# A change to a kernel

A Trainium2 kernel in raw Bass. Each change is traced through the code before it is run; then its result is given, and at the end why.

## The inputs

From the reference program:

~~~python
D_MODEL = 2048
BATCH = 1
SEQ = 256
DEPTH = 1
MIX_WIDTH = D_MODEL
HEAD_DIM = 128
ATTN_WIDTH = MIX_WIDTH // 2
ATTN_HEADS = ATTN_WIDTH // HEAD_DIM
POOL_WIDTH = MIX_WIDTH - ATTN_WIDTH
POOL_WINDOWS = (2, 4, 8, 16)
POOL_GROUPS = len(POOL_WINDOWS)
POOL_GROUP_WIDTH = POOL_WIDTH // POOL_GROUPS
IN_WIDTH = 3 * ATTN_WIDTH + POOL_WIDTH
MOBA_BLOCK = 256
MOBA_TOPK = 3
Q_CHUNK = 64
REL_BUCKETS = 32
REL_MAX_DIST = 1024
D_FF = 256 * ((8 * D_MODEL // 3 + 255) // 256)
CONV_WIDTH = 3
EPS = 1e-6
NEG = -1e30
DEPTH_2 = 2
N_META = 16
GRID_W = 64
EPS_2 = 1e-5
N_EVEN = (DEPTH_2 + 1) // 2
N_ODD = DEPTH_2 // 2
SSD_HEAD_DIM = 64
SSD_WIDTH = D_MODEL
SSD_HEADS = SSD_WIDTH // SSD_HEAD_DIM
SSD_GROUPS = 8
SSD_STATE = 128
SSD_GN = SSD_GROUPS * SSD_STATE
SSD_CONV = 5
SSD_CONV_CH = SSD_WIDTH + 2 * SSD_GN
CHUNK = 128
CONV_WIDTH_2 = D_MODEL
CONV_KERNEL = 31
IN_E = sum(IN_E_SIZES)
OUT_E = SSD_WIDTH + CONV_WIDTH_2
NA_HEAD_DIM = 64
NA_WIDTH = D_MODEL
NA_KH = 8
NA_KW = 16
def setup_inputs(seed=0):
    out = dict(first_inputs(seed))
    for name, value in second_inputs(seed + 1).items():
        if name != "x":
            out[name + "_2"] = value
    return out
def setup_inputs(seed=0):
    import zlib
    import numpy as np
    out = dict(_drawn_inputs(seed))
    spreads = {}
    factors = {'attn_norm_g': 3.832,
     'q_norm_g': 8.0,
     'k_norm_g': 8.0,
     'ffn_norm_g': 3.633,
     'conv_b': 7.642,
     'e_norm_g_2': 3.909,
     'e_conv_b_2': 3.938,
     'e_ssd_norm_g_2': 6.029,
     'e_dw_b_2': 8.0,
     'e_ln_g_2': 8.0,
     'e_ln_b_2': 8.0,
     'o_norm_g_2': 8.0,
     'o_rpb_2': 8.0,
     'final_norm_g_2': 22.183,
     'e_D_2': 64.0}
    for name, (base, spread) in spreads.items():
        noise = np.random.default_rng([zlib.crc32(name.encode()), seed]).standard_normal(out[name].shape)
        drawn = base * np.exp(spread * noise) if base else spread * noise
        out[name] = __import__('jax').numpy.asarray(drawn.astype(out[name].dtype))
    for name, factor in factors.items():
        out[name] = (out[name] * factor).astype(out[name].dtype)
    return out
~~~

## The kernel

This version passes the check below. Parts that the changes do not touch are left out, as marked.

~~~python
from contextlib import ExitStack
import concourse.bass as bass
import numpy as np
from concourse import mybir
P = 128
D = 2048
KT = D // P
META = 16
SEQ = 256
TOK = META + SEQ
HEADS = 8
FF = 5632
# ... lines 13 to 25 left out
NK, NR, NC, NS = 176, 88, 40, 44
# ... lines 27 to 34 left out
ADD, SUB, MUL, MAX = ALU.add, ALU.subtract, ALU.mult, ALU.max
PHASES = {
# ... lines 37 to 59 left out
SEGS = ((P, 0, 272), (P, 272, 144), (16, 416, 16))
FROM = ((0, P, 2 * P), (0, 0, 0))
BLOCKS = ((0, P, 2 * P), (TOK - P, TOK - 2 * P, 0))
DW = 432
class Slot:
    def __init__(self, phase, i, j, k, pair, add):
        self.phase, self.i, self.j, self.k, self.pair, self.add = phase, i, j, k, pair, add
    def at(self, per, extra):
        n = per * self.add + extra
        return self.pair * (2 * per) + n if not isinstance(self.pair, int) else 2 * per * self.pair + n
    def shifted(self, n):
        return Slot(self.phase, self.i, self.j + 12 * n, self.k + 6 * n, self.pair, self.add + n)
def slots(pair):
    return [Slot("ssd", pair, 12 * n, 6 * n, pair, n) for n in range(2)]
SLOT6, SLOT7 = Slot("ssd6", 0, 0, 0, 0, 6), Slot("ssd7", 0, 0, 0, 0, 7)
def program(nc, io):
    ctx = ExitStack()
    with ctx:
        base = 16512
        arena = [base]
        def at(name, cols, dtype=F32, offset=None):
            size = 2 if dtype == BF16 else 4
            shape, n = [P, cols], cols * size
            if offset is None:
                offset = arena[0]
                arena[0] += -(-n // 32) * 32
            return nc.alloc_sbuf_tensor_at(name, shape, dtype, offset=offset)
        raw = [at(f"raw{s}", CW) for s in range(RING)]
        whi = [at(f"whi{s}", CW, F32R) for s in range(RING)]
        wlo = [at(f"wlo{s}", CW, F32R) for s in range(RING)]
        x = at("x", KT * TOK)
        xhl = at("xhl", 2 * KT * XW, F32R)
        gaps = nc.alloc_sbuf_tensor_at("gaps", [P, KT * XW], F32, offset=arena[0] - 2 * KT * XW * 4)
        xh, xl = xhl[:, LINE:KT * XW], xhl[:, KT * XW + LINE:2 * KT * XW]
        LINES = 2 * LINE
        t2 = xhl[:, LINES:LINES + 2 * KT * SEQ]
        T0 = 3 * LINE
        th, tl = xhl[:, T0:T0 + KT * SEQ], xhl[:, T0 + KT * SEQ:T0 + 2 * KT * SEQ]
        Y = arena[0]
        arena[0] = Y + 2 * FT * SEQ * 4 + 256
        V0 = arena[0]
        vec = at("vec", NKEPT)
        ident = at("ident", P)
        ones = at("ones", P)
        tri = at("tri", 2 * DW, BF16)
        rs = [at("rs0", TOK)]
        S0 = arena[0]
        sq = at("sq", 2 * TOK)
        acc = at("acc", TOK)
        nv = at("nv", TOK)
        nt = at("nt", TOK)
        eps = at("eps", 2)
        U = arena[0]
        fhl = at("fhl", LINES + 2 * FT * SEQ, F32R, Y)
        f2 = fhl[:, LINES:LINES + 2 * FT * SEQ]
        ug = at("ug", SEQ + 2, F32, U)
        uv = at("uv", SEQ + 2, F32, U + 1056)
        cg = at("cg", SEQ, F32, S0)
        cv = at("cv", SEQ, F32, S0 + TOK * 4)
        a = Y + 32 * SEQ * 4 + LINES * 4
        b = a + 28288
        praw = at("praw", 8 * TOK, F32, a)
        pa = at("pa", 8 * TOK, F32, a + 8704)
        pb = at("pb", 6 * TOK, F32, a + 2 * 8704)
        poolw = [at("poolw0", 4 * SEQ, F32, a + 23936), at("poolw1", 4 * SEQ, F32, b + 24576)]
        corr = at("corr", 64, F32, a + 28032)
        btab = at("btab", HEADS * 384, F32, b)
        onehot = at("onehot", 384, F32, a + 8704)
        browt = at("browt", 384, F32, a + 2 * 8704)
        qk = at("qk", 512, F32, b + 12288)
        qkn = at("qkn", 512, F32, b + 14336)
        sqq = at("sqq", 512, F32, b + 16384)
        vq = at("vq", 512, F32, b + 18432)
        nq = at("nq", 512, F32, b + 20480)
        vt = at("vt", SEQ, F32, b + 22528)
        vr = at("vr", 2 * P, F32, b + 23552)
        xsq = [at(f"xsq{n}", 8 * TOK, F32, Y + n * 8704) for n in range(2)]
        sc = at("sc", 384, F32, U)
        pts = at("pts", 384, F32, S0)
        sm = at("sm", 8, F32, U + 1536)
        yah = at("yah", KT * TOK, F32R, Y)
        yal = at("yal", KT * TOK, F32R, Y + 17408)
        Y3 = Y + 34816 + KT * XW * 4
        zb = at("zb", KT * XW, F32, Y + 34816)
        uc = at("uc", KT * XW, F32, Y3)
        ybh = at("ybh", KT * XW, F32R, Y3)
# ... lines 146 to 152 stand in the diff
        eb = [at(f"eb{n}", 2 * DW, F32, s0 + 28672 + n * 3456) for n in range(2)]
        xr = [at(f"xr{n}", 3 * SEQ, F32, s0 + 35584 + n * 3072) for n in range(2)]
        cbm = [at(f"cbm{n}", DW, F32, s0 + 41728 + n * 1728) for n in range(2)]
        ez = [at(f"ez{n}", TOK, F32, s0 + 45184 + n * 1088) for n in range(2)]
        dtx = at("dtx", TOK, F32, s0 + 47360)
        dta = at("dta", TOK, F32, s0 + 48448)
        dtb = at("dtb", TOK, F32, s0 + 49536)
        dtc = at("dtc", TOK, F32, s0 + 50624)
        pad5 = [at(f"pad5{n}", TOK + 4, F32, (s0 + 51712, s0 + 52832, s0 + 54016, V0 + -(-VECS["ffn_conv"][0] // 8) * 32)[n]) for n in range(4)]
        ea = at("ea", 8, F32, s0 + 53952)
        acs = at("acs", TOK, F32, U)
        dtr = at("dtr", 3 * 64, F32, U + 1088)
        acsr = at("acsr", 3 * 64, F32, U + 1088 + 768)
        za = [nv, nt]
        gt = at("gt", TOK, F32, w)
        vt2 = at("vt2", TOK, F32, w + 1088)
        zt = at("zt", TOK, F32, w + 2176)
        c31 = at("c31", TOK, F32, w + 3264)
        u31 = at("u31", TOK + 30, F32, w + 4352)
        lsum = at("lsum", TOK, F32, w + 5568)
        lacc = at("lacc", TOK, F32, w + 6656)
        ars = at("ars", TOK, F32, w + 7744)
        lt = [at(f"lt{n}", TOK, F32, w + 8832 + n * 1088) for n in range(2)]
        lsq = at("lsq", 2 * TOK, F32, w + 11008)
        ohl = at("ohl", LINES + 2 * KT * SEQ, F32R, Y)
        o2 = ohl[:, LINES:LINES + 2 * KT * SEQ]
        n0 = Y + 34816
        cmask = at("cmask", 4 * 2 * NC, F32, w + 13184)
        btr = at("btr", 2 * 192, F32, n0)
        btm = at("btm", 4 * NK, F32, n0 + 3072)
        qt = at("qt", SEQ, F32, n0 + 6144)
        kt_ = at("kt", 4 * 72, F32, n0 + 7168)
        nvt = at("nvt", 2 * NK, F32, n0 + 1536)
        nz = at("nz", SEQ, F32, n0 + 9344)
        nzs = at("nzs", SEQ, F32, n0 + 10368)
        nvr = at("nvr", 4 * P, F32, n0 + 11392)
        nsc = [at(f"nsc{n}", NK, F32, n0 + (13440, 14144, 36864, 37568)[n]) for n in range(4)]
        nps = [at(f"nps{n}", 2 * SEQ, F32, n0 + (15104, 38272)[n]) for n in range(2)]
        nst = at("nst", 12, F32, n0 + 18176)
        nez = at("nez", SEQ, F32, n0 + 18240)
        no = at("no", SEQ, F32, n0 + 19264)
        result = at("result", KT * SEQ, F32, n0 + 20480)
        brow = nc.dram_tensor("bias_row", (HEADS, 384), F32, kind="Internal").ap()
        brows = nc.dram_tensor("bias_rows", (P, HEADS * 384), F32, kind="Internal").ap()
        arows = nc.dram_tensor("decay_rows", (64, TOK), F32, kind="Internal").ap()
        nrows = nc.dram_tensor("rpb_rows", (2 * NPAIR, 7, 64 * P), F32, kind="Internal").ap()
        bank = [ctx.enter_context(nc.psum_tensor(f"bank{n}", [P, 512], F32)) for n in range(8)]
        tapped, peg, pez, psum_l = ([bank[3][:, 0:TOK], bank[4][:, 0:TOK]], bank[5][:, 0:TOK],
                                    bank[6][:, 0:TOK], bank[7][:, 0:TOK])
        pin_bank = [bank[n] for n in (0, 1, 7, 3, 4, 5, 0, 1)]
        four = (bank[1], bank[0], bank[4], bank[5])
        mean, lrs, squares = bank[3][:, 0:TOK], bank[7][:, 0:TOK], bank[7][:, 0:TOK]
        le = [bank[6][:, 0:TOK], bank[3][:, 0:TOK]]
        sems = {}
        def sem(name):
            if name not in sems:
                sems[name] = ctx.enter_context(nc.semaphore(name))
            return sems[name]
        for s_ in range(RING):
            sem(f"raw_in{s_}")
        def chunk(phase, i, j):
            return i * PHASES[phase][1] + (first(phase, 1) + j)
        def turn(phase, i, j):
            return i * (PHASES[phase][1] // RING) + (first(phase, 1) + j) // RING
        def tile(phase, i, k):
            return i * PHASES[phase][2] + (first(phase, 2) + k)
        def pbank(phase, k):
            return bank[(first(phase, 2) + k) % 2]
        def wait_chunk_done(eng, phase, i, j):
            eng.wait_ge(sem("chunk_done"), chunk(phase, i, j) + (1 + RING))
        def wait_lo(eng, phase, i, j):
            eng.wait_ge(sem("lo_done"), chunk(phase, i, j) + (1 + RING))
        class Chain:
            def __init__(self, eng, name):
                self.eng, self.sem, self.base = eng, sem(name), 0
                self.begin()
            def begin(self, i=0, per=0, start=0):
                self.i, self.per, self.start, self.k = i, per, start, 0
            def mark(self, ins):
                ins.then_inc(self.sem, 1)
# ... lines 233 to 257 left out
        def vcol(name, k=0, i=0, per=0, rows=P):
            o = VECS[name][0] + k
            if isinstance(i, int):
                return vec[0:rows, o + per * i:o + per * i + 1]
            return vec[0:rows, bass.ds(i * per + o, 1)]
        def ncol(t, k, i, per, rows=P):
            if isinstance(i, int):
                return t[0:rows, k + per * i:k + per * i + 1]
            return t[0:rows, bass.ds(i * per + k, 1)]
        ALL_FROM, ALL_TO = turn("xbc", 0, 0) + 1, turn("outb", 0, 0) + 1
        block = ctx.enter_context(nc.Block())
        def vslot(name, S, per, extra):
            return vcol(name, per * S.add + extra, S.pair, 2 * per)
        @block.sync
        def _(sp):
# ... lines 273 to 279 left out
            def stream(phase, weights, tiles, per_tile, width=CW, first_tile=0, between=()):
                n, chunks, _ = PHASES[phase]
# ... lines 282 to 328 left out
            for n, half in enumerate((1, 0)):
# ... lines 330 to 356 left out
            with sp.Fori(0, NPAIR) as i:
# ... lines 358 to 361 left out
                for h in range(2):
                    for r in range(4):
                        rows = nrows[bass.ds(i * 2 + h, 1), 3 - r:7 - r, 55:55 + 32 * (P - 1)]
                        rows = rows.rearrange("a r (c n) -> c (a r) n", n=P - 1)[:, :, 0:48]
                        sp.dma_start(btr[32 * r:32 * r + 32, 192 * h:192 * h + 192].rearrange(
                            "c (r n) -> c r n", r=4), rows).then_inc(sem("btr_in"), 16)
                for j in range(4, 8):
                    load("na", i, j, io["w_na"], 4, j // 2, (j % 2) * CW, CW)
            for n, (tile_, half) in enumerate(((0, 0), (1, 0), (2, 0), (0, 1), (1, 1), (2, 1), (3, 0), (3, 1))):
# ... lines 371 to 374 left out
            for n, (lo_, hi_) in enumerate(STORES):
# ... lines 376 to 380 left out
        def _(pool):
# ... lines 382 to 410 left out
            def mixed(g, src, shift):
                w_ = 2 << g
# ... lines 413 to 415 left out
                for n in (2 * g, 2 * g + 1):
                    mean_ = p3(src, n, n + 1, META, TOK, shift)
                    behind_chunk()
                    gch.mark(G.tensor_scalar(mean_, mean_, 1.0 / w_, None, MUL))
# ... lines 420 to 441 left out
            def clamp(g, k):
# ... lines 443 to 445 left out
                for h in range(2):
                    for n, (rows, o, w_) in enumerate(SEGS):
                        c, t0 = n * 64 + 4 * g + 2 * k + h, h * TOK + FROM[0][n]
                        ins = G.tensor_scalar(ef[k][0:rows, h * DW + o:h * DW + o + w_], bc[2 * k][0:rows, t0:t0 + w_],
                                              acsr[0:rows, c:c + 1], 0.0, SUB, ALU.min)
# ... lines 451 to 456 left out
            for n in range(2):
                for h in range(2):
                    G.memset(ef[n][:, h * DW + 416:h * DW + 432], 0.0)
                    G.memset(eb[n][:, h * DW + 416:h * DW + 432], 0.0)
# ... lines 461 to 503 left out
            for h in range(2):
                for b_ in range(2):
                    ins = G.memset(by_row(btm, (2 * h + b_) * NK, (0, NC)[b_], 4), 0.0)
            ins.then_inc(sem("meta_ready"), 1)
            pool.wait_ge(sem("meta_ready"), 1)
            with pool.Fori(0, NPAIR) as i:
                pool.wait_ge(sem("btr_in"), i * 128 + 128)
                pool.wait_ge(sem("btm_free"), i + 1)
                for h in range(2):
                    raw_ = btr[:, 192 * h:192 * h + 192].rearrange("p (r n) -> p r n", r=4)
                    for b_ in range(2):
                        m_ = cmask[:, 4 * NC * b_:4 * NC * (b_ + 1)].rearrange("p (r n) -> p r n", r=4)
                        from_ = raw_[:, :, (8, 0)[b_]:(8, 0)[b_] + NC]
                        ins = G.tensor_tensor(by_row(btm, (2 * h + b_) * NK, (4, 0)[b_], NC), from_, m_, ADD)
                    ins.then_inc(sem("btr_free"), 1)
        @block.scalar
        def _(act):
# ... lines 521 to 553 left out
            def residual(phase, ph):
                def body(i, last=False, begun=False):
                    for j in range(PHASES[phase][1]):
                        if not (last and j >= PHASES[phase][1] - LEAD) and not (begun and j == 0):
# ... lines 558 to 565 left out
                if phase == "naout":
                    with act.Fori(2, 7) as i:
                        body(i)
                    body(7, last=True)
# ... lines 570 to 682 left out
            def up(i, last=False):
# ... lines 684 to 700 left out
                if last:
# ... lines 702 to 708 left out
            up(43, last=True)
# ... lines 710 to 718 left out
            A.activation(ea[0:64, 0:1], vcol("a_log", rows=64), ACT.Exp)
# ... lines 720 to 726 left out
            def silu_x(S, q):
                act.wait_ge(sem("c5_ready"), S.at(4, 4 + q + 1))
                gate(cx[(S.add + 1) % 2][q][:, :], c5[q][:, :], ACT.Silu, "cx_ready")
            def relu(S, k):
# ... lines 731 to 733 left out
                for h in range(2):
                    for n, (rows, o, w_) in enumerate(SEGS):
                        t0 = h * TOK + FROM[1][n]
                        ins = A.activation(eb[k][0:rows, h * DW + o:h * DW + o + w_], bc[2 * k + 1][0:rows, t0:t0 + w_],
                                           ACT.Relu, scale=-1.0,
                                           bias=ncol(acsr, n * 64 + 32 + 2 * k + h + 4 * S.add, S.pair, 8, rows))
                ins.then_inc(sem("folded"), 1)
            def exps(S, v):
# ... lines 742 to 745 left out
                A.activation(e_[0:16, :, 416:DW], e_[0:16, :, 416:DW], ACT.Exp,
# ... lines 747 to 832 left out
            for n, S in enumerate(slots(0)):
# ... lines 834 to 936 left out
        def _(pe):
            T = nc.tensor
# ... lines 939 to 942 left out
            def product(phase, i, j, k, mh, ml, kts, width, off, n, start, stop, to=None, done=True):
# ... lines 944 to 948 left out
                for n_, kt in enumerate(kts):
                    r, o = kt % (4 if phase == "dt" else 8), kt * width + off
                    wh, wl = whi[s][:, r * P:r * P + P], wlo[s][:, r * P:r * P + P]
                    head, last = start and n_ == 0, stop and n_ == len(kts) - 1
# ... lines 953 to 955 left out
                    T.matmul(to_, wh, xh_, start=head, stop=False)
                    T.matmul(to_, wh, xl_, start=False, stop=False)
                    ins = T.matmul(to_, wl, xh_, start=False, stop=last)
                if done:
                    ins.then_inc(sem("chunk_done"), 1)
            def joined(phase, i, j, k, m2, kts, start, stop, to=None, done=True):
# ... lines 962 to 965 left out
                for n_, kt in enumerate(kts):
                    r, o = kt % 8, 2 * kt * SEQ
                    wh, wl = whi[s][:, r * P:r * P + P], wlo[s][:, r * P:r * P + P]
                    head, last = start and n_ == 0, stop and n_ == len(kts) - 1
                    both_, high_ = by_lines(m2[:, o:o + 2 * SEQ]), by_lines(m2[:, o:o + SEQ])
                    T.matmul(by_lines(pb_[:, :]), wh, both_, start=head, stop=False)
                    ins = T.matmul(by_lines(pb_[:, 0:SEQ]), wl, high_, start=False, stop=last)
# ... lines 973 to 982 left out
            def norm(n, cols=TOK):
                T.matmul(bank[2][:, 0:cols], ones[:, :], acc[:, 0:cols], start=True,
# ... lines 985 to 989 left out
            for kt in range(8):
                pe.wait_ge(sem("xs_ready"), kt + 1)
                if kt < 2:
                    wh, wl = whi[0][:, kt * P:kt * P + P], wlo[0][:, kt * P:kt * P + P]
                    o = kt * SEQ
                    T.matmul(bank[0][:, 0:SEQ], wh, th[:, o:o + SEQ], start=kt == 0, stop=False)
                    T.matmul(bank[0][:, 0:SEQ], wh, tl[:, o:o + SEQ], start=False, stop=False)
                    T.matmul(bank[0][:, 0:SEQ], wl, th[:, o:o + SEQ], start=False, stop=False)
# ... lines 998 to 1006 left out
            T.matmul(bank[6][0:HEADS, 0:384], vec[0:33, o_:o_ + HEADS], onehot[0:33, :], start=True,
# ... lines 1008 to 1019 left out
            def scores(h):
                pe.wait_ge(sem("qkn_ready"), h)
                T.matmul(bank[3][:, 0:P], qkn[:, 0:P], qkn[:, SEQ:SEQ + P], start=True, stop=False)
                T.matmul(bank[3][:, P:384], qkn[:, P:SEQ], qkn[:, SEQ:2 * SEQ], start=False,
                         stop=True).then_inc(sem("scores_done"), 1)
            def turn_probs(h):
                pe.wait_ge(sem("p_ready"), h)
                for n in range(3):
                    ins = T.transpose(bank[5][:, n * P:n * P + P],
                                      sc[:, (0, P, 2 * P)[n]:(0, P, 2 * P)[n] + P], ident[:, :])
                ins.then_inc(sem("pt_done"), 1)
            def values(h):
                pe.wait_ge(sem("pts_ready"), h)
                pe.wait_ge(sem("vr_ready"), h)
                T.matmul(bank[4][:, 0:SEQ], vr[:, 0:P], pts[:, 0:SEQ], start=True, stop=False)
                T.matmul(bank[4][:, P:SEQ], vr[:, P:2 * P], pts[:, SEQ:384], start=False,
                         stop=True).then_inc(sem("pv_done"), 1)
            def turn_values(h, i, k):
                pe.wait_ge(sem("bank_free"), tile("qkv", i, k) + 3)
                for n in range(2):
                    ins = T.transpose(bank[6][:, n * P:n * P + P], vt[:, n * P:n * P + P], ident[:, :])
                ins.then_inc(sem("vtr_done"), 1)
            def pooling(g):
# ... lines 1043 to 1045 left out
                for half in range(2):
                    for kc in range(2):
                        o = (g % 2 * 2 + kc) * SEQ + half * P
                        m = (2 * g + kc) * TOK + META
                        ins = T.matmul(bank[7][:, half * SEQ:half * SEQ + SEQ], poolw[g // 2][:, o:o + P],
                                       praw[:, m:m + SEQ], start=kc == 0, stop=kc == 1)
                ins.then_inc(sem("pool_mm"), 1)
            def qkv(i, before=True, pooled=False):
                for j in range(12):
# ... lines 1055 to 1061 left out
                    if jj == 4:
                        pe.wait_ge(sem("sqq_ready"), i * 2 + (m + 1))
                        T.matmul(bank[2][:, :], ones[:, :], sqq[:, :], start=True,
                                 stop=True).then_inc(sem("ssq_done"), 1)
                        if attn:
                            turn_probs(i * 2 + m)
                    if jj == 5 and attn:
                        values(i * 2 + m)
                    if pooled and jj in (0, 3):
                        pooling(2 * m + jj // 3)
            qkv(0, False)
            with pe.Fori(1, 3) as i:
                qkv(i)
            pe.wait_ge(sem("poolw_in"), 32)
            qkv(3, pooled=True)
            def mixing(n, part, kts, out=None, start=False, stop=False, done=True):
                joined("mix", part, n, n % 2, f2, kts, start, stop, out, done)
            pe.wait_ge(sem("pool_free"), 4)
            pe.wait_ge(sem("bank_free"), tile("mix", 0, 0) + 1)
            mixing(0, 0, range(8, 16), start=True)
            turn_values(8, 3, 5)
            pe.wait_ge(sem("bank_free"), tile("mix", 0, 1) + 1)
            mixing(1, 0, range(8, 16), start=True)
            scores(8)
            pe.wait_ge(sem("vq_ready"), 8)
            mixing(2, 0, range(8, 16), bank[2], start=True)
            mixing(3, 0, range(8, 16), bank[7], start=True)
            turn_probs(8)
            pe.wait_ge(sem("y_ready"), 7)
            mixing(0, 1, range(7), done=False)
            values(8)
            mixing(1, 1, range(7), done=False)
            pe.wait_ge(sem("y_ready"), 8)
            mixing(0, 1, (7,), stop=True)
            mixing(1, 1, (7,), stop=True)
            mixing(2, 1, range(8), bank[2], stop=True)
            mixing(3, 1, range(8), bank[7], stop=True)
            for j in range(4):
                if j % 2 == 0:
                    pe.wait_ge(sem("bank_free"), tile("mix", 2, j // 2) - 1)
                joined("mix", 2, j, j // 2, f2, ktiles(j), j % 2 == 0, j % 2 == 1)
            with pe.Fori(3, 8) as i:
                for j in range(4):
                    if j % 2 == 0:
                        pe.wait_ge(sem("bank_free"), tile("mix", i, j // 2) + 1)
                    joined("mix", i, j, j // 2, f2, ktiles(j), j % 2 == 0, j % 2 == 1)
            pe.wait_ge(sem("xs_ready"), 16 + 8)
            stream_up(0, 0)
            pe.wait_ge(sem("xs_ready"), 16 + 16)
            stream_up(0, 1)
            pe.wait_ge(sem("acc_done"), 2 + 32)
            norm(1)
            stream_up(0, 2)
            stream_up(0, 3)
            with pe.Fori(1, 44) as i:
                for j in range(4):
                    stream_up(i, j)
            def down(i):
                for j in range(12):
                    kts = ktiles(j, 6, FT)
                    pe.wait_ge(sem("f_ready"), kts[-1] + 1)
                    joined("down", i, j, j // 6, f2, kts, j % 6 == 0, j % 6 == 5)
            with pe.Fori(0, 8) as i:
                down(i)
            for j in range(4):
                pe.wait_ge(sem("xs_ready"), 32 + 4 * (j + 1))
                if j == 3:
                    pe.wait_ge(sem("acc_done"), 2 + 48)
                    norm(2)
                product("dt", 0, j, 0, xh, xl, ktiles(j, 4, 16, 4), XW, 0, TOK, j == 0, j == 3)
            pe.sem_inc(sem("y_done"), 2)
            for j in range(8):
                stream_x("xbc", 0, j)
            pe.wait_ge(sem("acs_ready"), 1)
            for d in range(2):
                for n, from_ in enumerate(BLOCKS[d]):
                    o = (3 * d + n) * 64
                    T.transpose(bank[3][0:BK[n], o:o + 64], dtx[0:64, from_:from_ + BK[n]], ident[0:64, 0:64])
                    ins = T.transpose(bank[4][0:BK[n], o:o + 64], acs[0:64, from_:from_ + BK[n]],
                                      ident[0:64, 0:64])
# ... lines 1142 to 1153 stand in the diff
                pe.wait_ge(sem("masked"), S.at(1, 1))
                for d in range(2):
                    for k in range(2):
                        x_ = cx[S.add % 2][2 + k]
                        for n in range(2):
                            T.transpose(bank[4 + d][:, n * SEQ + k * P:n * SEQ + k * P + P],
                                        x_[:, BLOCKS[d][n]:BLOCKS[d][n] + P], ident[:, :])
                        o = d * SEQ + k * P
                        ins = T.transpose(bank[6][0:16, o:o + P], x_[:, BLOCKS[d][2]:BLOCKS[d][2] + 16],
                                          ident[:, :])
                ins.then_inc(sem("xt_done"), 1)
            def outputs(S, v):
                k, d = divmod(v, 2)
                if k == 0:
                    pe.wait_ge(sem("xr_ready"), S.at(2, d + 1))
                pe.wait_ge(sem("m_ready"), S.at(4, v + 2))
                e_ = (ef, eb)[d][k]
                for n, (_, o, w_) in enumerate(SEGS):
                    for h in range(2):
                        c, t0 = n * SEQ + k * P + 64 * h, FROM[d][n]
                        ins = T.matmul(bank[2 + k][64 * h:64 * h + 64, t0:t0 + w_], xr[d][:, c:c + 64],
                                       e_[:, h * DW + o:h * DW + o + w_], start=d == 0 and n == 0,
                                       stop=d == 1 and n == 2)
                ins.then_inc(sem("y_done"), 1)
            def slot(S, begin=False, end=False):
                def chunk_(j):
                    stream_x(S.phase, S.i, S.j + j)
                chunk_(0)
                chunk_(1)
                if begin:
                    similarity(S)
                chunk_(2)
                if begin:
                    chunk_(3)
                    pe.wait_ge(sem("dtr_ready"), 1)
                turning(S)
                if not begin:
                    chunk_(3)
                if end:
                    for k in range(2):
                        outputs(S, 2 * k)
                        outputs(S, 2 * k + 1)
                        stream_x("glu", 0, k)
                    return
                chunk_(4)
                chunk_(5)
                chunk_(6)
                if begin:
                    chunk_(7)
                for v in range(4):
                    outputs(S, v)
                if not begin:
                    chunk_(7)
                chunk_(8)
                chunk_(9)
                similarity(S.shifted(1))
                chunk_(10)
                chunk_(11)
            for n, S in enumerate(slots(0)):
                slot(S, begin=n == 0)
            with pe.Fori(1, 3) as i:
                for S in slots(i):
                    slot(S)
            slot(SLOT6)
            slot(SLOT7, end=True)
            for j in range(2, 12):
                stream_x("glu", 0, j)
            with pe.Fori(1, 8) as i:
                for j in range(12):
                    stream_x("glu", i, j)
            pe.wait_ge(sem("acc_done"), 2 + 64)
            norm(3)
            pe.wait_ge(sem("ya_ready"), 16)
            def outa(i, begin=False, spread=False):
                for j in range(8):
                    k = j // 2
                    if j % 2 == 0:
                        if not begin:
                            pe.wait_ge(sem("bank_free"), tile("outa", i, k) - 1)
                        elif k < 2:
# ... lines 1234 to 1236 left out
                    if begin and j == 3:
                        pe.wait_ge(sem("lsum_ready"), 1)
                        T.matmul(mean, ones[:, :], lsum[:, :], start=True,
                                 stop=True).then_inc(sem("mean_done"), 1)
                    if spread and j == 3:
                        pe.wait_ge(sem("lacc_ready"), 1)
                        T.matmul(bank[2][:, 0:TOK], ones[:, :], lacc[:, :], start=True,
# ... lines 1244 to 1253 left out
            def nscores(i):
                pe.wait_ge(sem("bank_free"), tile("na", i, 0) + 2)
                for b_ in range(2):
                    for h in range(2):
                        keys = kt_[64 * h:64 * h + 64, :].rearrange("p (r n) -> p r n", r=4)[:, :, 28 * b_:28 * b_ + NS]
                        out = bank[3 + 2 * b_ + h][:, 0:NK].rearrange("p (r n) -> p r n", r=4)
                        T.matmul(out, qt[64 * h:64 * h + 64, b_ * P:b_ * P + P], keys, start=True,
                                 stop=True).then_inc(sem("nscores_done"), 1)
            def nturn(i):
                pe.wait_ge(sem("np_ready"), i * 4)
                for h in range(2):
                    for b_ in range(2):
                        p_ = nsc[2 * b_ + h]
                        for n in range(2):
                            o = n * SEQ + b_ * P
                            ins = T.transpose(bank[3 + 2 * h][0:NR, o:o + P], p_[:, n * NR:n * NR + NR], ident[:, :])
                    ins.then_inc(sem("npt_done"), 1)
            def nvalues(i, back=0):
                pe.wait_ge(sem("nps_ready"), i * 2 - back * 2)
                pe.wait_ge(sem("nvr_ready"), i - back)
                for b_ in range(2):
                    for n in range(2):
                        for h in range(2):
                            c = (2 * b_ + n) * P + 64 * h
                            ins = T.matmul(bank[7][64 * h:64 * h + 64, b_ * P:b_ * P + P], nvr[0:NR, c:c + 64],
                                           nps[h][0:NR, n * SEQ + b_ * P:n * SEQ + b_ * P + P],
                                           start=n == 0, stop=n == 1)
                ins.then_inc(sem("npv_done"), 1)
            def nvturn():
                for n in range(4):
                    ins = T.transpose(bank[2][0:NR, n * P:n * P + P], nvt[:, n * NR:n * NR + NR], ident[:, :])
# ... lines 1285 to 1334 left out
            def last_products(i, last=False):
                for j in range(4):
                    if j % 2 == 0:
                        pe.wait_ge(sem("bank_free"), tile("naout", i, j // 2) + 1)
                    if last and j == 3:
                        pe.wait_ge(sem("acc_done"), 2 + 95)
                        T.matmul(bank[2][:, META:TOK], ones[:, :], acc[:, META:TOK], start=True, stop=False)
                    if last and j > 1:
# ... lines 1343 to 1347 left out
            last_products(7, last=True)
            pe.wait_ge(sem("sq_done"), 96)
            T.matmul(bank[2][:, META:TOK], ones[:, :], sq[:, TOK + META:2 * TOK], start=False,
                     stop=True).then_inc(sem("ss_done"), 1)
        @block.vector
        def _(dve):
# ... lines 1354 to 1433 left out
            a_, b_ = xsq[0], xsq[1]
# ... lines 1435 to 1438 left out
            ch.mark(V.tensor_tensor(b_[:, 0:4 * TOK], b_[:, 0:4 * TOK], b_[:, 4 * TOK:8 * TOK], ADD))
            split("pin", 0, 3)
            ch.wait()
            ch.link(V.tensor_tensor(a_[:, 0:4 * TOK], a_[:, 0:4 * TOK], b_[:, 0:4 * TOK], ADD))
# ... lines 1443 to 1564 left out
            def residual(phase, ph, off, n, gain=None):
# ... lines 1566 to 1585 left out
                def body(i, last=False, begun=False):
                    half = PHASES[phase][1] // 2
                    for j in range(PHASES[phase][1]):
                        if phase != "outb" and not (last and j >= PHASES[phase][1] - LEAD) and not (begun and j == 0):
                            split(phase, i, j)
                        if last and phase == "naout" and j == 3:
# ... lines 1592 to 1594 left out
                if phase == "naout":
# ... lines 1596 to 1611 left out
                    body(7, last=True)
# ... lines 1613 to 1651 left out
                                               in1=c[:, :], op0=MUL, op1=ADD))
                return V.scalar_tensor_tensor(out=c[:, :], in0=u[:, 2:SEQ + 2],
                                              scalar=vcol("ffn_conv", 4 * k + 2, i, 8),
                                              in1=c[:, :], op0=MUL, op1=ADD)
            def up(i, last=False):
                split("up", i, 1)
                halves(i, 1, 0, ug[:, 2:SEQ + 2])
                split("up", i, 2)
                taps(ug, cg, 0, i).then_inc(sem("cg_ready"), 1)
                split("up", i, 3)
                halves(i, 3, 1, uv[:, 2:SEQ + 2])
                if last:
                    split("down", 0, 0)
                else:
                    split("up", i, 4)
                ch.link(taps(uv, cv, 1, i))
                dve.wait_ge(sem("eg_up"), i + 1)
                ch.link(V.tensor_tensor(cg[:, :], nt[:, 0:SEQ], cv[:, :], MUL))
                both_of(cg[:, :], *pair_at(f2, 0, i, 1)).then_inc(sem("f_ready"), 1)
            up(0)
            ch.end()
            with dve.Fori(1, 43) as i:
                ch.begin(i, 7, 1)
                up(i)
            ch.end(42)
            up(43, last=True)
            ch.end()
            residual("down", 2, META, SEQ, "g_even")
            split("dt", 0, 0)
            split("dt", 0, 1)
            norm_begin(2, EPS2)
            split("dt", 0, 2)
            norm_end(2, rs[0])
            ch.link(V.memset(acc[:, :], 0.0))
            split("dt", 0, 3)
            H = slice(0, 64)
            wait_chunk_done(dve, "dt", 0, 3)
            freed("dt", 0, 0, V.tensor_tensor(dtx[H, :], pbank("dt", 0)[H, 0:TOK], rs[0][H, :], MUL))
            ch.link(V.tensor_scalar(dtx[H, :], dtx[H, :], vcol("dt_bias", rows=64), None, ADD))
            ch.link(V.tensor_scalar(dta[H, :], dtx[H, :], -1.0, None, MUL))
            V.tensor_tensor(dta[H, :], dta[H, :], dtx[H, :], MAX).then_inc(sem("dt_abs"), 1)
            split("xbc", 0, 0)
            ch.end()
            def series(first, last):
                for n in range(first, last - 1, -1):
                    ch.link(V.scalar_tensor_tensor(out=dtc[H, :], in0=dtc[H, :], scalar=2.0 / (2 * n + 1),
                                                   in1=dtb[H, :], op0=ADD, op1=MUL))
            def dt_ratio():
                dve.wait_ge(sem("dt_exp"), 1)
                ch.link(V.tensor_scalar(dtc[H, :], dtb[H, :], 2.0, None, ADD))
                ch.link(V.reciprocal(dtc[H, :], dtc[H, :]))
                ch.link(V.tensor_tensor(dta[H, :], dtb[H, :], dtc[H, :], MUL))
            def dt_square():
                ch.link(V.tensor_tensor(dtb[H, :], dta[H, :], dta[H, :], MUL))
                ch.link(V.tensor_scalar(dtc[H, :], dtb[H, :], 2.0 / 17, None, MUL))
                series(7, 7)
            def dt_softplus():
                ch.link(V.scalar_tensor_tensor(out=dtc[H, :], in0=dtc[H, :], scalar=2.0, in1=dta[H, :],
                                               op0=ADD, op1=MUL))
                ch.link(V.scalar_tensor_tensor(out=dtx[H, :], in0=dtx[H, :], scalar=0.0, in1=dtc[H, :],
                                               op0=MAX, op1=ADD))
                ch.link(V.tensor_scalar(dta[H, :], dtx[H, :], ea[H, 0:1], -1.0, MUL, MUL))
            def dt_sums():
                ch.link(V.tensor_tensor_scan(acs[H, :], dta[H, :], dta[H, :], 0.0, ADD, ALU.bypass))
                V.tensor_tensor(acs[32:64, :], dta[32:64, :], acs[32:64, :],
                                SUB).then_inc(sem("acs_ready"), 1)
            def low(S, j):
                split(S.phase, S.i, S.j + j)
            def evac_x(S, q):
                scaled(S.phase, S.i, S.j + 5 + 2 * q, S.k + 2 + q, pad5[q][:, 2:TOK + 2], rs[0])
            def taps_x(S, q):
                dve.wait_ge(sem("c5_begun"), S.at(4, 4 + q + 1))
                for n in range(1, 5):
                    ins = V.scalar_tensor_tensor(out=c5[q][:, :], in0=pad5[q][:, n:n + TOK],
                                                 scalar=vslot("conv5", S, 24, 24 + 6 * q + n), in1=c5[q][:, :],
                                                 op0=MUL, op1=ADD)
                    if n < 4:
                        ch.link(ins)
                ins.then_inc(sem("c5_ready"), 1)
            def masked(S):
# ... lines 1732 to 1738 stand in the diff
                dve.wait_ge(sem("xt_done"), S.at(1, 1))
                dve.wait_ge(sem("y_done"), S.at(4, 2))
                for d in range(2):
                    if isinstance(S.pair, int):
                        o = S.at(12, 96 * d)
                        dt_ = dtr[:, o:o + 12]
                    else:
                        dt_ = dtr[:, bass.ds(S.at(12, 96 * d), 12)]
                    dt_ = dt_.rearrange("p (h n) -> p n h", n=3)
                    V.tensor_tensor(
                        xr[d][0:16, 2 * SEQ:3 * SEQ].rearrange("p (h c) -> p h c", h=4),
                        bank[6][0:16, d * SEQ:d * SEQ + SEQ].rearrange("p (h c) -> p h c", h=4),
                        dt_[0:16, 2, :].unsqueeze(2).to_broadcast([16, 4, 64]), MUL)
                    V.tensor_tensor(
                        xr[d][:, 0:2 * SEQ].rearrange("p (n h c) -> p n h c", n=2, h=4),
                        bank[4 + d][:, :].rearrange("p (n h c) -> p n h c", n=2, h=4),
                        dt_[:, 0:2, :].unsqueeze(3).to_broadcast([P, 2, 4, 64]),
                        MUL).then_inc(sem("xr_ready"), 1)
            def weights(S, v):
                k, d = divmod(v, 2)
                if v == 0:
                    dve.wait_ge(sem("masked"), S.at(1, 1))
                dve.wait_ge(sem("e_done"), S.at(4, v + 1))
                e_ = (ef, eb)[d][k][:, :].rearrange("p (h n) -> p h n", h=2)
                for rows, o, w_ in ((P, 0, 416), (16, 416, 16)):
                    s_ = cbm[d][0:rows, o:o + w_].unsqueeze(1).to_broadcast([rows, 2, w_])
                    ins = V.tensor_tensor(e_[0:rows, :, o:o + w_], e_[0:rows, :, o:o + w_], s_, MUL)
                ins.then_inc(sem("m_ready"), 1)
            def evac_z(S, k):
                scaled(S.phase, S.i, S.j + 2 * k + 1, S.k + k, za[k][:, :], rs[0])
            def gated(S, k):
                dve.wait_ge(sem("ez_ready"), S.at(2, k + 1))
                dve.wait_ge(sem("y_done"), S.at(4, 2 * k + 4))
                ch.link(V.scalar_tensor_tensor(out=za[k][:, :], in0=cx[S.add % 2][2 + k][:, :],
                                               scalar=vslot("d_skip", S, 2, k),
                                               in1=bank[2 + k][:, 0:TOK], op0=MUL, op1=ADD))
                V.tensor_tensor(za[k][:, :], za[k][:, :], ez[k][:, :], MUL).then_inc(sem("y1_ready"), 1)
            def low_y(S, k):
                dve.wait_ge(sem("y1_ready"), S.at(2, k + 1))
                both(za[k][:, :], tok(yah, k + 2 * S.add, S.pair, 4, 0, TOK),
                     tok(yal, k + 2 * S.add, S.pair, 4, 0, TOK), vslot("g_ssd", S, 2, k)
                     ).then_inc(sem("ya_ready"), 1)
                add_square(k, S.at(2, 16 * 3 + k))
            def slot(S, begin=False, end=False):
                p, n = S.shifted(-1), S.shifted(1)
                if begin:
                    low(S, 0)
                    taps_x(p, 3)
                    masked(S)
                    low(S, 1)
                    evac_z(S, 0)
                    clamp_first()
                    low(S, 2)
                    evac_z(S, 1)
                    turned(S)
                    low(S, 3)
                    weights(S, 0)
                    weights(S, 1)
                    low(S, 4)
                else:
                    evac_x(p, 3)
                    low(S, 0)
                    taps_x(p, 3)
                    low(S, 1)
                    weights(S, 0)
                    evac_z(S, 0)
                    low(S, 2)
                    weights(S, 1)
                    low(S, 3)
                    turned(S)
                    evac_z(S, 1)
                weights(S, 2)
                if not end and not begin:
                    low(S, 4)
                weights(S, 3)
                if end:
                    gated(S, 0)
                    gated(S, 1)
                    low_y(S, 0)
                    low_y(S, 1)
# ... lines 1819 to 1850 left out
            def clamp_first():
                dve.wait_ge(sem("bc_in2"), 16)
                dve.wait_ge(sem("borders_ready"), 1)
                for h in range(2):
                    for n, (rows, o, w_) in enumerate(SEGS):
                        c, t0 = n * 64 + 2 + h, h * TOK + FROM[0][n]
                        ins = V.tensor_scalar(ef[1][0:rows, h * DW + o:h * DW + o + w_], bc[2][0:rows, t0:t0 + w_],
                                              acsr[0:rows, c:c + 1], 0.0, SUB, ALU.min)
# ... lines 1859 to 1893 left out
            for n, S in enumerate(slots(0)):
# ... lines 1895 to 2003 left out
            def nsoft_in(i, m):
                b_, h = divmod(m, 2)
# ... lines 2006 to 2008 left out
                o = (2 * h + b_) * NK
# ... lines 2010 to 2038 left out
            def keyed(i, j, k, to, r_):
                wait_chunk_done(dve, "na", i, j)
                from_ = pbank("na", k)
                if to is nvt:
                    meta, rows, dims = [[216, 2], [NS, 4], [1, 4]], [[172, 2], [NS, 4], [1, NC]], [[24, 2], [64, 4], [1, NC]]
                else:
                    meta, rows, dims = [[68, 2], [72, 4], [1, 4]], [[72, 4], [1, 64]], [[64, 4], [1, 64]]
                twice = [[0, 2], [4, 4], [1, 4]]
                V.tensor_tensor(view(to[:, 0:META], meta), view(from_[:, 0:META], twice), view(r_[:, 0:META], twice), MUL)
                freed("na", i, k, V.tensor_tensor(view(to[:, 4:TOK], rows), view(from_[:, META:TOK], dims),
# ... lines 2049 to 2110 left out
def _cols(a):
    if a.ndim == 1:
        return a.reshape(-1, P).T
# ... lines 2114 to 2118 left out
def _layout(i):
# ... lines 2120 to 2129 left out
    rel = _rows(np.concatenate([i["rel_bias"].T, np.ones((1, HEADS), f)], axis=0))
# ... lines 2131 to 2162 left out
    tri = np.concatenate([(t_[:, f:f + w_] - s_ - r) * q >= 0
                          for q, blocks, from_ in ((1, BLOCKS[0], FROM[0]), (-1, BLOCKS[1], FROM[1]))
                          for (_, _, w_), s_, f in zip(SEGS, blocks, from_)], axis=1).astype(int)
# ... lines 2166 to 2199 left out
~~~

## The check

Each version is built for the chip and then run in the instruction-level simulator with its race detector on. The run must end, and the outputs must be finite and agree with the reference within bounds. A version can fail by a data race, a semaphore race, a deadlock, NaN or inf, wrong values, a read of memory that it has not written, or a refusal by the build. The simulator fills memory that was never written with NaN and refuses most reads of bytes that still belong to an earlier tile.

## Change 1, to the kernel above

~~~diff
--- before.py
+++ after.py
@@ -146,7 +146,8 @@
         ybl = at("ybl", KT * XW, F32R, Y + 34816)
         w = Y3 + KT * XW * 4
         s0 = Y + 34816
-        cx = [[at(f"cx{p}{q}", TOK, F32, s0 + (4 * p + q) * 1088) for q in range(4)] for p in range(2)]
+        cxs = [at(f"cx{p}", 4 * TOK, F32, s0 + p * 4352) for p in range(2)]
+        cx = [[cxs[p][:, q * TOK:(q + 1) * TOK] for q in range(4)] for p in range(2)]
         c5 = [at(f"c5{n}", TOK, F32, s0 + 8704 + n * 1088) for n in range(4)]
         bc = [at(f"bc{v}", 2 * TOK, F32, s0 + 13056 + v * 2176) for v in range(4)]
         ef = [at(f"ef{n}", 2 * DW, F32, s0 + 21760 + n * 3456) for n in range(2)]
@@ -1142,12 +1143,12 @@
             ins.then_inc(sem("dt_turned"), 1)
             def similarity(S):
                 pe.wait_ge(sem("cx_ready"), S.at(4, 2))
-                b_, c_ = cx[S.add % 2][0], cx[S.add % 2][1]
-                for d in range(2):
-                    for n, (rows, o, w_) in enumerate(SEGS):
-                        s_, t0 = BLOCKS[d][n], FROM[d][n]
-                        ins = T.matmul(bank[6 + d][0:rows, o:o + w_], b_[:, s_:s_ + rows], c_[:, t0:t0 + w_],
-                                       start=True, stop=True)
+                b_, c_ = cxs[S.add % 2], cx[S.add % 2][1]
+                for d, n in ((0, 0), (0, 1), (0, 2), (1, 0), (1, 1)):
+                    _, o, w_ = SEGS[n]
+                    s_, t0 = BLOCKS[d][n], FROM[d][n]
+                    ins = T.matmul(bank[6 + d][:, o:o + w_], b_[:, s_:s_ + P], c_[:, t0:t0 + w_], start=True,
+                                   stop=True)
                 ins.then_inc(sem("cb_done"), 1)
             def turning(S):
                 pe.wait_ge(sem("cx_ready"), S.at(4, 4))
@@ -1732,7 +1733,8 @@
                 dve.wait_ge(sem("cb_done"), S.at(1, 1))
                 for d in range(2):
                     V.tensor_tensor(cbm[d][:, 0:416], bank[6 + d][:, 0:416], tri[:, d * DW:d * DW + 416], MUL)
-                    ins = V.tensor_tensor(cbm[d][0:16, 416:DW], bank[6 + d][0:16, 416:DW],
+                    last = 0 if d else 416
+                    ins = V.tensor_tensor(cbm[d][0:16, 416:DW], bank[6][0:16, last:last + 16],
                                           tri[0:16, d * DW + 416:d * DW + DW], MUL)
                 ins.then_inc(sem("masked"), 1)
             def turned(S):
~~~

### Trace

1. Hunks, in order.
   - Allocation: eight tensors `cx{p}{q}` of `TOK` columns become two tensors `cx0` and `cx1` of `4 * TOK` columns. `cx[p][q]` becomes a column slice of `cxs[p]`.
   - `similarity`: six matmuls become five. All use 128 stationary columns and all 128 output partitions of bank 6 or 7. `b_` is now the whole `cxs[S.add % 2]`. The pair d=1, n=2 is dropped. `cb_done` still gets one increment.
   - `masked`: the 16-row product for d=1 reads `bank[6][0:16, 0:16]` in place of `bank[7][0:16, 416:432]`.

2. Addresses. `TOK` is 16 + 256 = 272, so a tile is 1088 bytes and four are 4352. The old tile sat at `s0 + (4 * p + q) * 1088`. The new slice sits at `s0 + p * 4352 + q * 1088`, which is the same byte for every p and q. The end is `s0 + 8704`, where `c5` starts. There is no growth and no new overlap, and both operands keep 4-byte alignment.

3. Names and kinds. Does a slice serve where a tensor handle stood? The printed uses are `cx[...][q][:, :]` in `silu_x` and `gated`, `x_[:, BLOCKS[d][n]:...]` in `turning`, and `c_[:, t0:t0 + w_]`. Slicing a slice already occurs in this kernel: `th = xhl[:, T0:T0 + KT * SEQ]` is later read as `th[:, o:o + SEQ]`. The names `cx0` and `cx1` collide with no printed name. Uses of `cx` in left-out lines cannot be checked.

4. The matmuls by number, with `BLOCKS` = ((0, 128, 256), (144, 16, 0)).
   - d=0, n=0: stationary columns 0:128, moving 0:272, out `bank[6][:, 0:272]`.
   - d=0, n=1: stationary 128:256, moving 128:272, out 272:416.
   - d=0, n=2: stationary 256:384, moving 256:272, out 416:432. Formerly 256:272 onto 16 rows.
   - d=1, n=0: stationary 144:272, moving 0:272, out `bank[7][:, 0:272]`.
   - d=1, n=1: stationary 16:144, moving 0:144, out 272:416.

   Four of the five are what they were. Only d=0, n=2 has a new shape: 128 stationary columns, 16 moving columns, K = 128. Its output ends at 432 of 512 fp32 columns, so it stays in one bank.

5. Is stationary 256:384 written and in bounds? The tensor has 1088 columns. Columns 256:272 are the end of the q=0 tile, and 272:384 are columns 0:112 of the q=1 tile. The q=1 tile is `c_` itself. The wait is `pe.wait_ge(sem("cx_ready"), S.at(4, 2))`.
   - First slot: `S.at(4, 2)` = 2.
   - Slot 3 (pair 1, add 1): 8 + 4 + 2 = 14.
   - Slot 7: 4*7 + 2 = 30.

   `silu_x` raises `cx_ready` once per q and is keyed on `c5_ready` at `S.at(4, 4 + q + 1)`. Two increments past a multiple of four therefore stand for q=0 and q=1, if the activation calls run in q order; those calls are left out. The matmuls need all of `c_` under that same wait anyway, since d=0, n=0 streams columns 0:272. The added bytes are thus a subset of bytes that the same instruction group already needs. They are written under the `cxs` name through the slice, so they hold no NaN.

6. Can ACT overwrite the q=1 tile while the new stationary read is in flight? The last matmul of the group, d=1, n=1, still streams `c_[:, 0:144]` and completes after d=0, n=2, because the Trainium skill's TensorE page says matmuls start and complete in program order. Whatever protects `c_` through the last matmul protects the added columns 0:112 too. The parity agrees as well: both operands use `S.add % 2`, and `silu_x` writes `(S.add + 1) % 2` for the following slot. `SLOT6` reads parity 0, `SLOT7` parity 1.

7. Do rows 16:128 of the third product harm anything? Each output element depends on one stationary column only, so the extra C columns land in rows 16 to 127 and leave rows 0 to 15 as B tokens 256:272 against C tokens 256:272. `masked` reads `bank[6][:, 0:416]` and `bank[6][0:16, 416:432]`, so the surplus is never read. `start=True` with 128 output partitions now clears the written bits of bank 6 in all four quadrants. The Trainium skill's PSUM page says that only bits are cleared and old data stays readable. Nothing in the group accumulates: every matmul has `start=True, stop=True`, and columns 0:272, 272:416 and 416:432 are disjoint. Bank 6's first two results therefore survive as data.

8. Is the replacement for the dropped d=1, n=2 product equal? The old one was stationary 0:16 (`BLOCKS[1][2]` = 0) against moving 0:16 (`FROM[1][2]` = 0). `bank[6][0:16, 0:16]` comes from d=0, n=0, with stationary 0:128 and moving 0:272, so its rows 0:16 and columns 0:16 are B tokens 0:16 against C tokens 0:16. The values are identical, and they are read before masking because the mask goes to `cbm[0]`, not back to PSUM. `last` is 416 for d=0 and 0 for d=1, as needed. The mask operand remains `tri[0:16, d * DW + 416:d * DW + DW]`, 16 columns, with shapes matching on all three operands. Only one tensor input is in PSUM, and both start at partition 0.

9. Order into the reader. `cb_done` rides on d=1, n=1, the last matmul. Program-order completion makes all bank 6 writes land before `dve.wait_ge(sem("cb_done"), S.at(1, 1))` passes. The count stays one per slot: 1, then 2, up to 8. After `similarity`, PE goes on to chunks whose tiles lie in `pbank`, bank 0 or 1, so bank 6 is not rewritten there.

10. Order out of the reader. The last DVE op now touches bank 6, which `turning` overwrites at `bank[6][0:16, o:o + P]`, with o from 0 to 384. Could a transpose collide with the moved read? `turning` begins with `pe.wait_ge(sem("masked"), S.at(1, 1))` after its `cx_ready` wait, and `ins.then_inc(sem("masked"), 1)` sits on exactly that moved read, the d=1 product. Completion of the read raises the semaphore, so the collision is excluded. Bank 7 loses its final reader and is idle sooner, which adds no access.

11. Next similarity against the turned read of bank 6. `similarity(S.shifted(1))` follows `outputs(S, 0)` and `outputs(S, 1)`, which wait for `xr_ready` at `S.at(2, 1)` and `S.at(2, 2)`. In `turned` that increment follows the bank 6 read for each d on the in-order DVE queue. The wider third matmul enters no quadrant that d=0, n=0 did not already write under the same ordering.

12. Consumers. `weights` reads `cbm[d][0:rows, o:o + w_]` for (P, 0, 416) and (16, 416, 16), and both regions are still written for d=0 and d=1. No wait belonged to the dropped matmul alone.

13. Weighing. No printed line yields a fault. The riskiest new access is the stationary read of `cxs` columns 272:384, closed by the `cx_ready` wait at `S.at(4, 2)`, which already had to cover `c_`. Next comes the moved bank 6 read, closed by `masked` being raised on that instruction. What remains is a left-out use of `cx` that expects a tensor handle. The forecast is a pass.

Verdict before the run: it passes the check (chance of passing: 94 in 100).

### Result

The version passed the check. It also gave the right result on a Trainium2 chip.

## Why change 1 passed

A near version read memory that it had not written, or went out of bounds:

~~~text
RuntimeError: Attempt to read data for sbuf tensor bnext0_114 (id: 71) accessed memory that's potentially conflicting with
  - cx00_106 (line 86, 
~~~

From that version to this one:

~~~diff
--- before.py
+++ after.py
@@ -147,6 +147,6 @@
         w = Y3 + KT * XW * 4
         s0 = Y + 34816
-        cx = [[at(f"cx{p}{q}", TOK, F32, s0 + (4 * p + q) * 1088) for q in range(4)] for p in range(2)]
-        bnext = [at(f"bnext{p}", 2 * TOK, F32, s0 + 4 * p * 1088) for p in range(2)]
+        cxs = [at(f"cx{p}", 4 * TOK, F32, s0 + p * 4352) for p in range(2)]
+        cx = [[cxs[p][:, q * TOK:(q + 1) * TOK] for q in range(4)] for p in range(2)]
         c5 = [at(f"c5{n}", TOK, F32, s0 + 8704 + n * 1088) for n in range(4)]
         bc = [at(f"bc{v}", 2 * TOK, F32, s0 + 13056 + v * 2176) for v in range(4)]
@@ -1144,5 +1144,5 @@
             def similarity(S):
                 pe.wait_ge(sem("cx_ready"), S.at(4, 2))
-                b_, c_ = bnext[S.add % 2], cx[S.add % 2][1]
+                b_, c_ = cxs[S.add % 2], cx[S.add % 2][1]
                 for d, n in ((0, 0), (0, 1), (0, 2), (1, 0), (1, 1)):
                     _, o, w_ = SEGS[n]
~~~

The riskiest place is the third product for d=0, whose stationary operand `b_[:, s_:s_ + P]` covers columns 256:384. The B tile holds only 272 columns, so 272:384 are columns 0:112 of the q=1 tile. Three lines keep this right. `cxs = [at(f"cx{p}", 4 * TOK, ...)]` with `cx = [[cxs[p][:, q * TOK:(q + 1) * TOK] ...` makes the wide read and the narrow writes belong to one tensor. `pe.wait_ge(sem("cx_ready"), S.at(4, 2))` already had to cover all of `c_`, hence those columns.

The near version differed in exactly that: `bnext{p}` was a second tensor laid over the separate `cx{p}{q}` tensors at the same bytes. Its message refuses the read of `bnext0_114` because the bytes conflict with `cx00_106`. The rule, from the message and the stated check, is that in the simulator most reads of bytes must be made under the tensor that last wrote them.

The values hold too. The surplus rows 16:128 of `bank[6]` columns 416:432 are never read, and `bank[6][0:16, 0:16]` is B tokens 0:16 against C tokens 0:16, the dropped d=1 product. The `masked` increment sits on the moved read, and `turning` waits for it.

The trace in hindsight. The forecast was right. Step 5 decided it: the columns 272:384 are written "under the `cxs` name through the slice", and the wait already covers `c_`. Steps 8 and 10 close the value and the bank 6 reuse. Recounted: 4 * 1088 = 4352; `S.at(4, 2)` gives 2, 14 and 30 for slots 0, 3 and 7; the output ends at column 432 of 512. Step 3 left unseen uses of `cx` open and step 5 assumed q order in left-out calls; the simulator pass shows that neither broke the check, and the chip run gave the right result.

To carry over. When an operand is widened past its tile into a neighbour, check that one tensor spans both, that the writers use slices of that tensor, and that the existing wait covers the neighbour's writer.
